# A change to a kernel

A Trainium2 kernel in Tile. Each change is traced through the code before it is run; then its result is given, and at the end why.

## The inputs

From the reference program:

~~~python
D_MODEL = 1024
BATCH = 1
SEQ = 512
DEPTH = 4
CHUNK = 64
N_MIXERS = 3
N_GLA = (DEPTH + 2) // 3
N_MLA = (DEPTH + 1) // 3
N_CONV = DEPTH // 3
ALPHA = (2 * DEPTH) ** 0.25
BETA = (8 * DEPTH) ** -0.25
LN_EPS = 1e-5
RMS_EPS = 1e-6
PLE_DIM = 256
D_FF = 4 * D_MODEL
MAX_OFFSET = 4096
GLA_HEADS = 4
GLA_DK = D_MODEL // 2 // GLA_HEADS
GLA_DV = D_MODEL // GLA_HEADS
GLA_GATE_RANK = 16
GLA_TAU = 16.0
GLA_HK = GLA_HEADS * GLA_DK
GLA_HV = GLA_HEADS * GLA_DV
GLA_SPLITS = [GLA_HK, 2 * GLA_HK, 2 * GLA_HK + GLA_HV, 2 * GLA_HK + GLA_HV + D_MODEL]
GLA_IN = 2 * GLA_HK + GLA_HV + D_MODEL + GLA_GATE_RANK
MLA_HEADS = 8
MLA_NOPE = 128
MLA_ROPE = 64
MLA_V = 128
MLA_Q_RANK = 256
MLA_KV_RANK = 256
MLA_IN = MLA_Q_RANK + MLA_KV_RANK + MLA_ROPE
ROPE_BASE = 10000.0
Q_BLOCK = 128
CONV_WIDTH = 3
kernel_name = 'hybrid_gla_mla_shortconv_deepnorm_trunk'
~~~

The reference program's inputs, by name, type and shape:

~~~text
x: float32 [1, 512, 1024]
p: float32 [4, 1, 512, 256]
positions: int32 [1, 512]
gla_w_in: float32 [2, 1024, 3088]
gla_w_gate_up: float32 [2, 16, 512]
gla_b_gate: float32 [2, 512]
gla_norm_g: float32 [2, 256]
gla_w_out: float32 [2, 1024, 1024]
mla_w_in: float32 [1, 1024, 576]
mla_q_norm: float32 [1, 256]
mla_kv_norm: float32 [1, 256]
mla_w_uq: float32 [1, 256, 1536]
mla_w_ukv: float32 [1, 256, 2048]
mla_w_out: float32 [1, 1024, 1024]
conv_w_in: float32 [1, 1024, 3072]
conv_w: float32 [1, 3, 1024]
conv_w_out: float32 [1, 1024, 1024]
ln_g: float32 [4, 2, 1024]
ln_b: float32 [4, 2, 1024]
mlp_w1: float32 [4, 1024, 4096]
mlp_w2: float32 [4, 4096, 1024]
ple_w_gate: float32 [4, 1024, 1024]
ple_w_proj: float32 [4, 256, 1024]
~~~

## The kernel

This version passes the check below.

~~~python
import math
from contextlib import ExitStack
import numpy as np
import concourse.bass as bass
import concourse.tile as tile
from concourse import mybir
from concourse._compat import with_exitstack
F32 = mybir.dt.float32
F32R = mybir.dt.float32r
I32 = mybir.dt.int32
AF = mybir.ActivationFunctionType
ALU = mybir.AluOpType
AX = mybir.AxisListType
ENG = mybir.EngineType
P = 128
T = 512
NT = T // P
D = 1024
KB = D // P
DEPTH = 4
ALPHA = (2 * DEPTH) ** 0.25
LN_EPS = 1e-5
RMS_EPS = 1e-6
GH = 4
TAU = 16.0
AHEAD = 1
LEVELS = (64, 32, 16, 8, 4, 2, 1)
MH = 8
NEG = -1.0e30
MAGIC = 12582912.0
PIECE = 512
def _pieces(x, bits, n):
    out = []
    for _ in range(n - 1):
        s = 2.0 ** (bits - 1 - math.floor(math.log2(abs(x))))
        c = math.floor(x * s) / s
        out.append(c)
        x -= c
    out.append(float(np.float32(x)))
    return out
@with_exitstack
def trunk(ctx: ExitStack, tc: tile.TileContext, I: dict, out: bass.AP, layers=range(DEPTH)):
    nc = tc.nc
    V, A, G, PE, SP = nc.vector, nc.scalar, nc.gpsimd, nc.tensor, nc.sync
    wraw = ctx.enter_context(tc.tile_pool(name="wraw", bufs=2))
    wspl = ctx.enter_context(tc.tile_pool(name="wspl", bufs=4))
    r8 = ctx.enter_context(tc.tile_pool(name="r8", bufs=10))
    xnp = ctx.enter_context(tc.tile_pool(name="xnp", bufs=4))
    t2 = ctx.enter_context(tc.tile_pool(name="t2", bufs=8))
    gbp = ctx.enter_context(tc.tile_pool(name="gbp", bufs=1))
    cp = ctx.enter_context(tc.tile_pool(name="cp", bufs=1))
    sm = ctx.enter_context(tc.tile_pool(name="sm", bufs=2))
    pp = ctx.enter_context(tc.tile_pool(name="pp", bufs=8, space=bass.MemoryType.PSUM))
    dp = ctx.enter_context(tc.tile_pool(name="dp", bufs=2, space=bass.MemoryType.DRAM))
    ctx.enter_context(tc.manual_schedule(engines={ENG.PE}))
    cnt = [0]
    def nm(s):
        cnt[0] += 1
        return f"{s}_{cnt[0]}"
    def ring(shape, dt=F32):
        return r8.tile(shape, dt, tag="r8", name=nm("r"))
    def tmp(dt=F32, shape=(P, T)):
        return t2.tile(list(shape), dt, tag="t2", name=nm("t"))
    def bank():
        return pp.tile([P, T], F32, tag="ps", name=nm("ps"))
    def small(n, tag, bufs=2):
        return sm.tile([P, n], F32, tag=tag, name=nm(tag), bufs=bufs)
    def f(ap):
        return ap.bitcast(F32)
    def split(h, l, src, pre=None):
        A.copy(h, src)
        return V.tensor_tensor(out=l, in0=src, in1=f(h), op=ALU.subtract)
    def wload(ap, n=2048):
        raw = wraw.tile([P, 2048], F32, tag="raw", name=nm("raw"))
        h = wspl.tile([P, 2048], F32R, tag="wh", name=nm("wh"))
        l = wspl.tile([P, 2048], F32R, tag="wl", name=nm("wl"))
        SP.dma_start(raw[:, :n], ap)
        for c in range(0, n, PIECE):
            split(h[:, c : c + PIECE], l[:, c : c + PIECE], raw[:, c : c + PIECE])
        return h, l
    def v3(pair, c):
        return tuple(t.rearrange("p (k c) -> p k c", c=c) for t in pair)
    def mm3(o, a, b, start, stop):
        (ah, al), (bh, bl) = a, b
        PE.matmul(o, ah, bh, start=start, stop=False)
        PE.matmul(o, ah, bl, start=False, stop=False)
        PE.matmul(o, al, bh, start=False, stop=stop)
    ident = cp.tile([P, P], F32, tag="ident", name="ident")
    masks = cp.tile([P, len(LEVELS) + 1, P], I32, tag="masks", name="masks")
    ones = cp.tile([P, P], F32R, tag="ones", name="ones")
    nhalf = cp.tile([P, 4], F32, tag="nhalf", name="nhalf")
    bgate = cp.tile([P, 2, 4], F32, tag="bgate", name="bgate")
    normg = cp.tile([P, 2, 2], F32, tag="normg", name="normg")
    convw = cp.tile([P, 3, KB], F32, tag="convw", name="convw")
    freq = cp.tile([P, 2], F32, tag="freq", name="freq")
    perm = cp.tile([P, P], F32R, tag="perm", name="perm")
    def load_constants():
        V.memset(nhalf, -0.5)
        V.memset(f(ones), 1.0)
        praw = tmp()[:, :P]
        for t, n in ((bgate, "gla_bg"), (ident, "c_ident"), (masks, "c_masks"), (normg, "gla_ng"), (convw, "conv_w"),
                     (freq, "c_freq"), (praw, "c_perm")):
            SP.dma_start(t, I[n])
        A.copy(perm, praw)
    pend = []
    def flush(n=None):
        k = len(pend) if n is None else min(n, len(pend))
        for _ in range(k):
            pend.pop(0)()
    def rstd_of(dst, src, n, scale, eps):
        V.tensor_scalar(out=dst, in0=src, scalar1=scale, scalar2=eps, op0=ALU.mult, op1=ALU.add)
        G.tensor_tensor(out=dst, in0=dst, in1=nhalf[:, :n], op=ALU.pow)
    def ln_half(z, st, hf):
        V.bn_stats(st[:, 6 * hf : 6 * hf + 6], z[:, hf * 512 : hf * 512 + 512])
    def ln_apply(z, st, gb):
        mv = small(2, "mv")
        V.bn_aggr(mv, st.rearrange("p (a b) -> p a b", b=6))
        rs = small(1, "rs")
        rstd_of(rs, mv[:, 1:2], 1, 1.0, LN_EPS)
        V.scalar_tensor_tensor(out=z, in0=z, scalar=mv[:, 0:1], in1=gb[:, 0, :], op0=ALU.subtract, op1=ALU.mult)
        V.scalar_tensor_tensor(out=z, in0=z, scalar=rs, in1=gb[:, 1, :], op0=ALU.mult, op1=ALU.add)
    def ln_tr(t, z, xh, xl):
        for c in range(2):
            ps = bank().rearrange("p (k q) -> p k q", q=P)
            for k in range(4):
                PE.transpose(ps[:, k, :], z[:, (c * 4 + k) * P : (c * 4 + k + 1) * P], ident)
            sl = slice(t * P, t * P + P)
            split(xh[c][:, :, sl], xl[c][:, :, sl], ps)
    def new_xT():
        xh = [ring([P, 4, T], F32R) for _ in range(2)]
        xl = [ring([P, 4, T], F32R) for _ in range(2)]
        return xh, xl
    def load_gb(i, j):
        gb = gbp.tile([P, 2, D], F32, tag="gb", name=nm("gb"))
        SP.dma_start(gb[:, 0, :], I["ln_g"][2 * i + j : 2 * i + j + 1, :].broadcast_to([P, D]))
        SP.dma_start(gb[:, 1, :], I["ln_b"][2 * i + j : 2 * i + j + 1, :].broadcast_to([P, D]))
        return gb
    def xk(x, k, sl=slice(None)):
        xh, xl = x
        return xh[k // 4][:, k % 4, sl], xl[k // 4][:, k % 4, sl]
    def stat_group(w, cb, x, nk=KB, sl=slice(None), o=None, hooks={}):
        ps = bank() if o is None else o
        for k in range(nk):
            if k in hooks:
                hooks[k]()
            c = slice(cb * P, cb * P + P)
            mm3(ps[:, sl], (w[0][:, k, c], w[1][:, k, c]), xk(x, k, sl), k == 0, k == nk - 1)
        return ps
    def nat_group(lhs, ws, t, hooks={}):
        ps = bank()
        n = len(ws) * 4
        for k in range(n):
            if k in hooks:
                hooks[k]()
            w = ws[k // 4]
            mm3(ps, lhs(k, t), (w[0][:, k % 4, :], w[1][:, k % 4, :]), k == 0, k == n - 1)
        return ps
    def add_norm(lhs, unit, xn, gb, scaled, pre=None):
        sts = [small(12, f"st{t}", 1) for t in range(NT)]
        new = []
        for hf in range(2):
            ws = [v3(wload(unit(hf, c)), 512) for c in range(2)]
            for t in range(NT):
                hk = pre(t) if hf == 0 and pre else {}
                if hf == 1 and t >= 2:
                    new = new or [new_xT()]
                    hk = {5: lambda t=t: ln_tr(t - 2, xn[t - 2], *new[0])}
                ps = nat_group(lhs, ws, t, hk)
                z = xn[t][:, hf * 512 : hf * 512 + 512]
                if scaled:
                    V.scalar_tensor_tensor(out=z, in0=z, scalar=ALPHA, in1=ps, op0=ALU.mult, op1=ALU.add)
                else:
                    V.tensor_tensor(out=z, in0=z, in1=ps, op=ALU.add)
                ln_half(xn[t], sts[t], hf)
                if hf == 1:
                    ln_apply(xn[t], sts[t], gb)
        return new[0]
    def out_proj(i, lhs, wname, j, xn, pre=None):
        return add_norm(lhs, lambda hf, c: I[wname][j, hf, c], xn, load_gb(i, 0), True, pre)
    def mlp(i, x, xn):
        def hidden_out(ps, hh, hl, fb):
            r = tmp()
            A.activation(r, ps, AF.Relu)
            A.activation(r, r, AF.Square)
            split(hh[:, fb, :], hl[:, fb, :], r)
        hid = {}
        def up(g):
            ws = [v3(wload(I["mlp_w1"][i, 2 * g + u]), 256) for u in range(2)]
            hh, hl = ring([P, 4, T], F32R), ring([P, 4, T], F32R)
            hid[g] = (hh, hl)
            if g > 0:
                for fb in range(4):
                    hidden_out(stat_group(ws[fb // 2], fb % 2, x), hh, hl, fb)
                return
            pss = [bank() for _ in range(4)]
            for half in range(2):
                for fb in range(4):
                    hk = {}
                    if half == 0 and fb in (1, 3):
                        hk = {2: lambda t=2 + fb // 2: ln_tr(t, xn[t], *x)}
                    stat_group(ws[fb // 2], fb % 2, x, sl=slice(half * 256, half * 256 + 256), o=pss[fb], hooks=hk)
                    if half == 1:
                        hidden_out(pss[fb], hh, hl, fb)
        def lhs_of(g):
            hs = [hid.pop(2 * g), hid.pop(2 * g + 1)]
            def lhs(k, t):
                s = slice(t * P, t * P + P)
                return tuple(h[:, k % 4, s] for h in hs[k // 4])
            return lhs
        def down(g):
            lhs = lhs_of(g)
            for hf in range(2):
                ws = [v3(wload(I["mlp_w2"][i, hf, 2 * g + c]), 512) for c in range(2)]
                for t in range(NT):
                    ps = nat_group(lhs, ws, t)
                    z = xn[t][:, hf * 512 : hf * 512 + 512]
                    if g == 0:
                        V.scalar_tensor_tensor(out=z, in0=z, scalar=ALPHA, in1=ps, op0=ALU.mult, op1=ALU.add)
                    else:
                        V.tensor_tensor(out=z, in0=z, in1=ps, op=ALU.add)
        up(0)
        up(1)
        for g in range(3):
            up(2 * g + 2)
            down(g)
            up(2 * g + 3)
        return add_norm(lhs_of(3), lambda hf, c: I["mlp_w2"][i, hf, 6 + c], xn, load_gb(i, 1), False)
    def ple(i, x, xn, last):
        pT = v3(wload(I["pT"][i], 1024), 512)
        wp = v3(wload(I["ple_proj"][i]), 1024)
        proj = [ring([P, 4, T]) for _ in range(2)]
        for db in range(KB):
            ps = bank()
            for k in range(2):
                c = slice(db * P, db * P + P)
                mm3(ps, (wp[0][:, k, c], wp[1][:, k, c]), (pT[0][:, k, :], pT[1][:, k, :]), k == 0, k == 1)
            A.copy(proj[db // 4][:, db % 4, :], ps)
            if db == 1:
                ln_tr(2, xn[2], *x)
            if db == 5:
                ln_tr(3, xn[3], *x)
        if not last:
            nh, nl = new_xT()
            xd = dp.tile([T, D], F32, tag="xd", name=nm("xd"))
        else:
            nh = nl = xd = None
        ins = None
        for db in range(KB):
            if db % 2 == 0:
                wg = v3(wload(I["ple_gate"][i, db // 2]), 256)
            xh, xl = xk(x, db)
            xs = tmp()
            V.tensor_tensor(out=xs, in0=f(xh), in1=f(xl), op=ALU.add)
            sg = tmp()
            if last and db == KB - 1:
                ps = bank()
                for q in range(2):
                    sl = slice(256 * q, 256 * q + 256)
                    stat_group(wg, db % 2, x, sl=sl, o=ps)
                for q in range(2):
                    sl = slice(256 * q, 256 * q + 256)
                    A.activation(sg[:, sl], ps[:, sl], AF.Sigmoid)
                    V.tensor_tensor(out=sg[:, sl], in0=sg[:, sl], in1=proj[db // 4][:, db % 4, sl], op=ALU.mult)
                    V.tensor_tensor(out=sg[:, sl], in0=sg[:, sl], in1=xs[:, sl], op=ALU.add)
                    SP.dma_start(out[db * P : db * P + P, sl], sg[:, sl])
                continue
            ps = stat_group(wg, db % 2, x)
            A.activation(sg, ps, AF.Sigmoid)
            V.tensor_tensor(out=sg, in0=sg, in1=proj[db // 4][:, db % 4, :], op=ALU.mult)
            V.tensor_tensor(out=sg, in0=sg, in1=xs, op=ALU.add)
            if last:
                SP.dma_start(out[db * P : db * P + P, :], sg)
                continue
            ins = split(nh[db // 4][:, db % 4, :], nl[db // 4][:, db % 4, :], sg)
            def back(sg=sg, db=db):
                ps = bank().rearrange("p (t q) -> p t q", q=P)
                for t in range(NT):
                    PE.transpose(ps[:, t, :], sg[:, t * P : t * P + P], ident)
                o = tmp()
                o3 = o.rearrange("p (t q) -> p t q", q=P)
                A.copy(o3, ps)
                SP.dma_start(xd.rearrange("(t p) d -> p t d", p=P)[:, :, db * P : db * P + P], o3)
            pend.append(back)
            if len(pend) > 2:
                flush(1)
        return (nh, nl), xd, ins
    def load_xn(xd, after):
        xn = []
        with tc.issue_after(after.ins):
            for t in range(NT):
                z = xnp.tile([P, D], F32, tag="xn", name=nm("xn"))
                A.dma_start(z, xd[t * P : t * P + P, :])
                xn.append(z)
        return xn
    def gla(i, j, x, xd, first=None):
        em, exps = [], []
        k4, q4, T4 = ring([P, GH, T]), ring([P, GH, T]), ring([P, GH, T])
        def load(name, u):
            return v3(wload(I[name][j, u]), 256)
        w = load("gla_k", 0) if first is None else v3(first[:2], 256)
        pss = [bank(), bank()]
        for k in range(KB):
            for h in range(2):
                c = slice(h * P, h * P + P)
                mm3(pss[h], (w[0][:, k, c], w[1][:, k, c]), xk(x, k), k == 0, k == KB - 1)
        for h in range(2):
            A.copy(k4[:, h, :], pss[h])
        if first is None:
            graw = wraw.tile([P, 2048], F32, tag="raw", name=nm("raw"))
            SP.dma_start(graw[:, :1536], I["gla_g"][j])
        else:
            graw = first[2]
        gs = wspl.tile([P, 2048], F32R, tag="wh", name=nm("wh"))
        ul = wspl.tile([P, 2048], F32R, tag="wl", name=nm("wl"))
        r32, s32 = (w[:, :1024].rearrange("p (n c) -> p n c", c=32) for w in (graw, gs))
        A.copy(s32[:, :, 0:16], r32[:, :, 0:16])
        V.tensor_tensor(out=s32[:, :, 16:32], in0=r32[:, :, 16:32], in1=f(s32[:, :, 0:16]), op=ALU.subtract)
        uc = slice(1024, 1536)
        A.copy(gs[0:64, uc], graw[0:64, uc])
        A.copy(ul[64:128, uc], graw[64:128, uc])
        V.tensor_tensor(out=gs[64:128, uc], in0=graw[64:128, uc], in1=f(ul[64:128, uc]), op=ALU.subtract)
        ps = bank()
        g8 = gs[:, :1024].rearrange("p (k c) -> p k c", c=P)
        for k in range(KB):
            xh, xl = xk(x, k)
            PE.matmul(ps, g8[:, k, :], xh, start=k == 0, stop=False)
            PE.matmul(ps, g8[:, k, :], xl, start=False, stop=k == KB - 1)
        gm = tmp(F32R)
        A.copy(gm, ps)
        for r0 in (32, 96):
            rows = slice(r0, r0 + 32)
            V.tensor_tensor(out=gm[rows], in0=ps[rows], in1=f(gm[rows]), op=ALU.subtract)
        flush()
        def gate_logs():
            for hh in range(GH):
                z = bank()
                c = slice(1024 + hh * P, 1024 + hh * P + P)
                PE.matmul(z, gs[:, c], gm, start=True, stop=True)
                b = bgate[:, j, hh : hh + 1]
                e = tmp()
                A.activation(e, z, AF.Abs, bias=b)
                m = tmp()
                V.tensor_scalar(out=m, in0=z, scalar1=b, scalar2=0.0, op0=ALU.add, op1=ALU.min)
                last = A.activation(e, e, AF.Exp, scale=-1.0)
                em.append((e, m))
            with tc.issue_after(last.ins):
                for hh, (e, m) in enumerate(em):
                    last = A.activation(e, e, AF.Ln, bias=1.0)
                    V.tensor_tensor(out=m, in0=m, in1=e, op=ALU.subtract)
                    for t in range(NT):
                        s = slice(t * P, t * P + P)
                        V.tensor_tensor_scan(T4[:, hh, s], f(ones), m[:, s], 0.0, ALU.mult, ALU.add)
            exps.append(last)
        w = load("gla_k", 1)
        if first is not None:
            load_constants()
        for cb in range(2):
            A.copy(k4[:, 2 + cb, :], stat_group(w, cb, x))
            if cb == 0:
                gate_logs()
        Pd = ring([P, GH, NT, P])
        St = [ring([P, 2, 3, 256]) for _ in range(2)]
        def act_exp(o, a):
            with tc.issue_after(exps[0].ins):
                exps.append(A.activation(o, a, AF.Exp, scale=1.0 / TAU))
        def tt(ap, t):
            return ap[:, t * P : t * P + P]
        def bank3():
            return bank().rearrange("p (t q) -> p t q", q=P)
        def single(h, mi, factors):
            e = []
            def prep():
                hl = tmp(F32R), tmp(F32R)
                split(*hl, factors())
                e.extend(hl)
            def mm():
                ps = bank()
                for n, m in enumerate(e):
                    PE.matmul(ps, ones, m, start=n == 0, stop=n == 1)
                keep(h, mi, ps.rearrange("p (t q) -> p t q", q=P))
            return prep, mm
        def keep(h, mi, ps):
            V.copy_predicated(Pd[:, h], masks[:, mi, :].unsqueeze(1).broadcast_to([P, NT, P]), ps)
        def own(h):
            def factors():
                y = tmp()
                V.tensor_tensor(out=y, in0=q4[:, h, :], in1=k4[:, h, :], op=ALU.mult)
                return y
            return single(h, len(LEVELS), factors)
        def neighbour(h):
            def factors():
                e = tmp()[:, : T // 2]
                y = tmp()
                t2v, k2v, y2v = (a.rearrange("p (n c) -> p n c", c=2) for a in (T4[:, h, :], k4[:, h, :], y))
                G.tensor_tensor(out=e, in0=t2v[:, :, 1], in1=t2v[:, :, 0], op=ALU.subtract)
                act_exp(e, e)
                for c in range(2):
                    V.tensor_tensor(out=y2v[:, :, c], in0=k2v[:, :, 1 - c], in1=e, op=ALU.mult)
                V.tensor_tensor(out=y, in0=y, in1=q4[:, h, :], op=ALU.mult)
                return y
            return single(h, len(LEVELS) - 1, factors)
        def level(h, li):
            e = []
            def prep():
                b = LEVELS[li]
                nb = T // (2 * b)
                d = tmp()
                tv = T4[:, h, :].rearrange("p (n c b) -> p n c b", c=2, b=b)
                dv = d.rearrange("p (n c b) -> p n c b", c=2, b=b)
                ref = tv[:, :, 0, b - 1 : b].broadcast_to([P, nb, b])
                G.tensor_tensor(out=dv[:, :, 0, :], in0=ref, in1=tv[:, :, 0, :], op=ALU.subtract)
                G.tensor_tensor(out=dv[:, :, 1, :], in0=tv[:, :, 1, :], in1=ref, op=ALU.subtract)
                act_exp(d, d)
                kE = tmp()
                V.tensor_tensor(out=kE, in0=k4[:, h, :], in1=d, op=ALU.mult)
                qE = tmp()
                (G if li % 2 else V).tensor_tensor(out=qE, in0=q4[:, h, :], in1=d, op=ALU.mult)
                e.extend((kE, qE))
            def mm():
                ps = bank3()
                for t in range(NT):
                    PE.matmul(ps[:, t, :], tt(e[0], t), tt(e[1], t), start=True, stop=True)
                if li:
                    keep(h, li, ps)
                else:
                    A.copy(Pd[:, h], ps)
                    G.memset(Pd[64:128, h, :, 0:64], 0.0)
            return prep, mm
        def inter(h):
            e = {}
            def prep():
                e["g"] = small(3, "gend")
                t3 = T4[:, h, :].rearrange("p (t q) -> p t q", q=P)[:, 0:3, :]
                act_exp(e["g"], t3[:, :, P - 1])
                d = e["d"] = tmp()[:, : 3 * P]
                G.tensor_tensor(out=d.rearrange("p (t q) -> p t q", q=P),
                                in0=t3[:, :, P - 1 : P].broadcast_to([P, 3, P]), in1=t3, op=ALU.subtract)
                act_exp(d, d)
                V.tensor_tensor(out=d, in0=k4[:, h, : 3 * P], in1=d, op=ALU.mult)
            def turn():
                ps = bank()
                for t in range(3):
                    PE.transpose(tt(ps, t), tt(e["d"], t), ident)
                kI = e["k"] = tmp()[:, : 3 * P]
                A.copy(kI, ps[:, : 3 * P])
            def mm():
                st = St[h // 2][:, h % 2]
                for n in range(2):
                    ps = bank()
                    os = [(t, ps[:, t % 2 * 256 : t % 2 * 256 + 256]) for t in range(2 * n, min(2 * n + 2, 3))]
                    for t, o in os:
                        PE.matmul(o, tt(e["k"], t), v[t][:, h * 256 : h * 256 + 256], start=True, stop=True)
                    for t, o in os:
                        if t == 0:
                            A.copy(st[:, 0, :], o)
                        else:
                            V.scalar_tensor_tensor(out=st[:, t, :], in0=st[:, t - 1, :], scalar=e["g"][:, t : t + 1],
                                                   in1=o, op0=ALU.mult, op1=ALU.add)
            return [(prep, turn), (lambda: None, mm)]
        def q_in(h):
            def prep():
                eT = tmp()
                act_exp(eT, T4[:, h, :])
                V.tensor_tensor(out=q4[:, h, :], in0=q4[:, h, :], in1=eT, op=ALU.mult)
            return (lambda: None), prep
        items = []
        for h in range(GH):
            mine = [level(h, li) for li in range(len(LEVELS) - 1)] + [neighbour(h), own(h)]
            more = [(inter(h - 1), (2, 5))] if 0 < h < 3 else [(inter(2), (1, 3)), (inter(3), (4, 6))] if h == 3 else []
            for n, m in enumerate(mine):
                items.append(m)
                items += [it[at.index(n)] for it, at in more if n in at]
            items.append(q_in(h))
        prepped, done, groups = [0], [0], [0]
        def step(last=False):
            groups[0] += 1
            while done[0] < len(items) and (last or done[0] * 17 < groups[0] * len(items)):
                while prepped[0] < min(done[0] + 1 + AHEAD, len(items)):
                    items[prepped[0]][0]()
                    prepped[0] += 1
                items[done[0]][1]()
                done[0] += 1
        for u in range(2):
            w = load("gla_q", u)
            for cb in range(2):
                h = 2 * u + cb
                A.mul(q4[:, h, :], stat_group(w, cb, x), 128.0 ** -0.5)
                if h >= 2:
                    step()
        v = [xnp.tile([P, D], F32, tag="xn", name=nm("v")) for _ in range(NT)]
        for hf in range(2):
            ws = [v3(wload(I["gla_v"][j, hf, c]), 512) for c in range(2)]
            for t in range(NT):
                ps = nat_group(lambda k, t: xk(x, k, slice(t * P, t * P + P)), ws, t)
                vi = A.copy(v[t][:, hf * 512 : hf * 512 + 512], ps)
                step()
        r = [ring([P, 4, T]) for _ in range(2)]
        for u in range(4):
            w = load("gla_r", u)
            for cb in range(2):
                b = 2 * u + cb
                A.copy(r[b // 4][:, b % 4, :], stat_group(w, cb, x))
                step()
        step(True)
        for b in range(KB):
            rb = r[b // 4][:, b % 4, :]
            with tc.issue_after(exps[-1].ins):
                A.activation(rb, rb, AF.Silu)
            V.tensor_scalar(out=rb, in0=rb, scalar1=normg[:, j, b % 2 : b % 2 + 1], scalar2=None, op0=ALU.mult)
        if xd is None:
            xd = I["x"]
        xn = load_xn(xd, vi)
        oT = [None] * NT
        osc = {}
        def pv(t):
            ss = small(4, "ss")
            pss = []
            osc[t] = [tmp(), tmp()]
            for hp in range(2):
                ps = bank()
                pss.append(ps)
                for hh in range(2):
                    h = 2 * hp + hh
                    o = ps[:, hh * 256 : hh * 256 + 256]
                    if t:
                        PE.matmul(o, q4[:, h, t * P : t * P + P], St[hp][:, hh, t - 1, :], start=True, stop=False)
                    PE.matmul(o, Pd[:, h, t, :], v[t][:, h * 256 : h * 256 + 256], start=t == 0, stop=True)
                for hh in range(2):
                    h = 2 * hp + hh
                    o = ps[:, hh * 256 : hh * 256 + 256]
                    c = slice(hh * 256, hh * 256 + 256)
                    A.activation(osc[t][hp][:, c], o, AF.Square, accum_out=ss[:, h : h + 1])
            rs = small(4, "rs4")
            rstd_of(rs, ss, 4, 1.0 / 256, RMS_EPS)
            for hp in range(2):
                o = osc[t][hp]
                for hh in range(2):
                    h = 2 * hp + hh
                    c = slice(hh * 256, hh * 256 + 256)
                    V.tensor_scalar(out=o[:, c], in0=pss[hp][:, c], scalar1=rs[:, h : h + 1], scalar2=None, op0=ALU.mult)
        def gate(t):
            oT[t] = ring([P, 2, KB, P], F32R)
            for c in range(2):
                ps = bank().rearrange("p (k q) -> p k q", q=P)
                for k in range(4):
                    PE.transpose(ps[:, k, :], osc[t][c][:, k * P : k * P + P], ident)
                y = tmp()
                y3 = y.rearrange("p (k q) -> p k q", q=P)
                V.tensor_tensor(out=y3, in0=ps, in1=r[c][:, :, t * P : t * P + P], op=ALU.mult)
                split(oT[t][:, 0, c * 4 : c * 4 + 4, :], oT[t][:, 1, c * 4 : c * 4 + 4, :], y3)
        def pre(t):
            if t == 0:
                pv(0)
                pv(1)
                pv(2)
                gate(0)
                pv(3)
                gate(1)
                return {4: lambda: gate(2)}
            return {4: lambda: gate(3)} if t == 1 else {}
        return out_proj(i, lambda k, t: (oT[t][:, 0, k, :], oT[t][:, 1, k, :]), "gla_out", j, xn, pre), xn
    def mla(i, x, xd, dep):
        gq = gbp.tile([P, 2, D], F32, tag="gb", name=nm("gq"))
        gain = gq[:, 0, 0:512]
        SP.dma_start(gq[:, 0, 0:512], I["mla_gain"][0:1, :].broadcast_to([P, 512]))
        posi = gq[:, 0, 512:1024].bitcast(I32)
        SP.dma_start(posi, I["pos"].broadcast_to([P, T]))
        misc = ring([P, 2, T])
        COS, SIN = misc[:, 0, :], misc[:, 1, :]
        ws = [v3(wload(I["mla_c"][c]), 512) for c in range(2)]
        cn = []
        cT = (ring([P, 4, T], F32R), ring([P, 4, T], F32R))
        def c_tr(t):
            ps = bank().rearrange("p (k q) -> p k q", q=P)
            for k in range(4):
                PE.transpose(ps[:, k, :], cn[t][:, k * P : k * P + P], ident)
            sl = slice(t * P, t * P + P)
            split(cT[0][:, :, sl], cT[1][:, :, sl], ps)
        for t in range(NT):
            hk = {6: lambda t=t: c_tr(t - 1)} if t else {5: flush}
            ps = nat_group(lambda k, t: xk(x, k, slice(t * P, t * P + P)), ws, t, hk)
            ss = small(2, "ss2")
            o = tmp()
            for c in range(2):
                cc = slice(c * 256, c * 256 + 256)
                sq = A.activation(o[:, cc], ps[:, cc], AF.Square, accum_out=ss[:, c : c + 1])
            rs = small(2, "rs2")
            rstd_of(rs, ss, 2, 1.0 / 256, RMS_EPS)
            for c in range(2):
                cc = slice(c * 256, c * 256 + 256)
                V.scalar_tensor_tensor(out=o[:, cc], in0=ps[:, cc], scalar=rs[:, c : c + 1], in1=gain[:, cc],
                                       op0=ALU.mult, op1=ALU.mult)
            cn.append(o)
        wk = v3(wload(I["mla_kr"], 1024), 128)
        ps_kr = stat_group(wk, 0, x, hooks={6: lambda: c_tr(3)})
        with tc.issue_after(dep.ins):
            V.tensor_copy(SIN, posi)
            V.tensor_scalar(out=SIN, in0=SIN, scalar1=freq[:, 0:1], scalar2=None, op0=ALU.mult)
            V.tensor_scalar(out=COS, in0=SIN, scalar1=1.0 / (2 * math.pi), scalar2=MAGIC, op0=ALU.mult, op1=ALU.add)
            V.tensor_scalar(out=COS, in0=COS, scalar1=MAGIC, scalar2=None, op0=ALU.subtract)
            for c in _pieces(2 * math.pi, 8, 4):
                V.scalar_tensor_tensor(out=SIN, in0=COS, scalar=-c, in1=SIN, op0=ALU.mult, op1=ALU.add)
            tp = float(np.float32(2 * math.pi))
            pi = float(np.nextafter(np.float32(math.pi), np.float32(0)))
            V.tensor_scalar(out=COS, in0=SIN, scalar1=pi, scalar2=-tp, op0=ALU.is_gt, op1=ALU.mult)
            V.tensor_tensor(out=SIN, in0=SIN, in1=COS, op=ALU.add)
            V.tensor_scalar(out=COS, in0=SIN, scalar1=-pi, scalar2=tp, op0=ALU.is_lt, op1=ALU.mult)
            V.tensor_tensor(out=SIN, in0=SIN, in1=COS, op=ALU.add)
            V.tensor_scalar(out=SIN, in0=SIN, scalar1=pi, scalar2=-pi, op0=ALU.min, op1=ALU.max)
            V.scalar_tensor_tensor(out=COS, in0=SIN, scalar=-1.0, in1=SIN, op0=ALU.mult, op1=ALU.max)
            V.tensor_scalar(out=COS, in0=COS, scalar1=-1.0, scalar2=math.pi / 2, op0=ALU.mult, op1=ALU.add)
            with tc.issue_after(sq.ins):
                A.activation(COS, COS, AF.Sin)
                A.activation(SIN, SIN, AF.Sin)
            V.tensor_scalar(out=SIN, in0=SIN, scalar1=freq[:, 1:2], scalar2=None, op0=ALU.mult)
        def rope(put, ps, scale):
            h, l, y = tmp(F32R), tmp(F32R), tmp()
            A.mul(h, ps, scale)
            V.scalar_tensor_tensor(out=l, in0=ps, scalar=scale, in1=f(h), op0=ALU.mult, op1=ALU.subtract)
            V.scalar_tensor_tensor(out=y, in0=ps, scalar=scale, in1=COS, op0=ALU.mult, op1=ALU.mult)
            def fin():
                sw = bank()
                PE.matmul(sw, perm, h, start=True, stop=False)
                PE.matmul(sw, perm, l, start=False, stop=True)
                z = tmp()
                V.tensor_tensor(out=z, in0=sw, in1=SIN, op=ALU.mult)
                V.tensor_tensor(out=y, in0=y, in1=z, op=ALU.add)
                put(y)
            pend.append(fin)
        kr = ring([P, 2, T], F32R)
        rope(lambda y: split(kr[:, 0, :], kr[:, 1, :], y), ps_kr, 1.0)
        def lat_group(w, cb, b0):
            ps = bank()
            for k in range(2):
                c = slice(cb * P, cb * P + P)
                mm3(ps, (w[0][:, k, c], w[1][:, k, c]), (cT[0][:, b0 + k, :], cT[1][:, b0 + k, :]), k == 0, k == 1)
            return ps
        wv = v3(wload(I["mla_uv"]), 1024)
        v = [xnp.tile([P, D], F32, tag="xn", name=nm("v")) for _ in range(NT)]
        def values(t):
            for hf in range(2):
                ps = bank()
                for k in range(2):
                    c = slice(hf * 512, hf * 512 + 512)
                    s = slice(t * P, t * P + P)
                    mm3(ps, (cT[0][:, 2 + k, s], cT[1][:, 2 + k, s]), (wv[0][:, k, c], wv[1][:, k, c]), k == 0, k == 1)
                dst = v[t][:, hf * 512 : hf * 512 + 512]
                vi = A.copy(dst, ps)
            return vi
        for t in range(NT - 1):
            values(t)
            if t == 1:
                flush()
        qs = 192.0 ** -0.5
        qr = ring([P, 4, T], F32R), ring([P, 4, T], F32R)
        wr = v3(wload(I["mla_uqr"], 1024), 512)
        top, low = slice(0, 64), slice(64, 128)
        def q_rope(b):
            even, odd = (qr[b // 2][:, 2 * (b % 2) + e, :] for e in range(2))
            def put(y):
                x = tmp(F32R)
                A.copy(even[top], y[top])
                A.copy(x[low], y[low])
                V.tensor_tensor(out=x[top], in0=y[top], in1=f(even[top]), op=ALU.subtract)
                V.tensor_tensor(out=odd[low], in0=y[low], in1=f(x[low]), op=ALU.subtract)
                G.dma_start(even[low], x[top])
                G.dma_start(odd[top], x[low])
            rope(put, lat_group(wr, b, 0), qs)
        q_rope(0)
        wq = v3(wload(I["mla_uqn"]), 1024)
        wk = v3(wload(I["mla_uk"]), 1024)
        prob, probT, obank, heads = {}, {}, {}, {}
        def head(h):
            qk = heads[h] = ring([P, 4, T], F32R)
            ps = lat_group(wq, h, 0)
            A.mul(qk[:, 0, :], ps, qs)
            V.scalar_tensor_tensor(out=qk[:, 1, :], in0=ps, scalar=qs, in1=f(qk[:, 0, :]), op0=ALU.mult, op1=ALU.subtract)
            split(qk[:, 2, :], qk[:, 3, :], lat_group(wk, h, 2))
        def score(h, t):
            ps = bank()
            n = (t + 1) * P
            sl = slice(t * P, t * P + P)
            qk = heads[h]
            mm3(ps[:, :n], (qk[:, 0, sl], qk[:, 1, sl]), (qk[:, 2, :n], qk[:, 3, :n]), True, False)
            for p in range(2):
                PE.matmul(ps[:, :n], qr[h // 4][:, h % 4, sl], kr[:, p, :n], start=False, stop=p == 1)
            V.memset(ps[0:64, n - 64 : n], NEG)
            mx = small(1, "mx", 4)
            V.tensor_reduce(out=mx, in_=ps[:, :n], axis=AX.X, op=ALU.max, negate=True)
            e = tmp()
            sme = small(1, "sme", 4)
            A.activation(e[:, :n], ps[:, :n], AF.Exp, bias=mx, accum_out=sme)
            V.reciprocal(sme, sme)
            V.tensor_scalar(out=e[:, :n], in0=e[:, :n], scalar1=sme, scalar2=None, op0=ALU.mult)
            prob[h, t] = e
        items = [(h, t) for h in range(MH) for t in range(NT)]
        head(0)
        flush()
        head(1)
        for n in range(3):
            score(*items[n])
        vi = values(NT - 1)
        head(2)
        xn = load_xn(xd, vi)
        oT = {}
        def ptr(h, t):
            e = prob.pop((h, t))
            ps = bank()
            for s in range(t + 1):
                PE.transpose(ps[:, s * P : s * P + P], e[:, s * P : s * P + P], ident)
            pt = tmp()
            n = (t + 1) * P
            if t % 2:
                A.copy(pt[:, :n], ps[:, :n])
            else:
                V.tensor_copy(pt[:, :n], ps[:, :n])
            probT[h, t] = pt
        def pvm(h, t):
            if t == 0:
                obank[h] = bank()
            o = obank[h]
            pt = probT.pop((h, t))
            for s in range(t + 1):
                PE.matmul(o[:, t * P : t * P + P], v[s][:, h * P : h * P + P], pt[:, s * P : s * P + P],
                          start=s == 0, stop=s == t)
            if t == NT - 1:
                if h % 2 == 0:
                    oT[h // 2] = ring([P, 4, T], F32R)
                split(oT[h // 2][:, h % 2, :], oT[h // 2][:, 2 + h % 2, :], obank.pop(h))
        def advance(n):
            if n < len(items):
                score(*items[n])
                if n % NT == 3 and 2 < n // NT + 2 < MH:
                    head(n // NT + 2)
                if n % 8 == 4 and n // 8 < 3:
                    q_rope(n // 8 + 1)
                if n % 8 == 6:
                    flush()
            if 0 <= n - 3 < len(items):
                ptr(*items[n - 3])
            if 0 <= n - 5 < len(items):
                pvm(*items[n - 5])
        for n in range(3, len(items) + 2):
            advance(n)
        def pre(t):
            return {n + 1: lambda n=n: advance(len(items) + 2 + n) for n in range(3)} if t == 0 else {}
        def lhs(k, t):
            s = slice(t * P, t * P + P)
            return oT[k // 2][:, k % 2, s], oT[k // 2][:, 2 + k % 2, s]
        return out_proj(i, lhs, "mla_out", 0, xn, pre), xn
    def conv(i, x, xd):
        oT = []
        xn = None
        for u in range(4):
            wc = [v3(wload(I["conv_in"][s, u]), 256) for s in range(1)]
            if u % 2 == 0:
                oT.append((ring([P, 4, T], F32R), ring([P, 4, T], F32R)))
            ct, zt = [], []
            for cb in range(2):
                ps = stat_group(wc[0], cb, x)
                c = tmp()
                ci = A.copy(c, ps)
                ct.append(c)
                flush()
            wu = v3(wload(I["conv_in"][1, u]), 256)
            for cb in range(2):
                b = 2 * u + cb
                ps = stat_group(wu, cb, x)
                y = ct[cb]
                V.tensor_tensor(out=y, in0=y, in1=ps, op=ALU.mult)
                z = tmp()
                V.tensor_scalar(out=z, in0=y, scalar1=convw[:, 2, b : b + 1], scalar2=None, op0=ALU.mult)
                for d in (1, 2):
                    V.scalar_tensor_tensor(out=z[:, d:], in0=y[:, : T - d], scalar=convw[:, 2 - d, b : b + 1],
                                           in1=z[:, d:], op0=ALU.mult, op1=ALU.add)
                zt.append(z)
            wb = v3(wload(I["conv_in"][2, u]), 256)
            for cb in range(2):
                b = 2 * u + cb
                ps = stat_group(wb, cb, x)
                z = zt[cb]
                V.tensor_tensor(out=z, in0=z, in1=ps, op=ALU.mult)
                split(oT[b // 4][0][:, b % 4, :], oT[b // 4][1][:, b % 4, :], z)
            if u == 2:
                xn = load_xn(xd, ci)
        def lhs(k, t):
            s = slice(t * P, t * P + P)
            return oT[k // 4][0][:, k % 4, s], oT[k // 4][1][:, k % 4, s]
        return out_proj(i, lhs, "conv_out", 0, xn), xn
    x = new_xT()
    first = wraw.tile([P, 2048], F32, tag="raw", name="raw_first")
    fh = wspl.tile([P, 2048], F32R, tag="wh", name="wh_first")
    fl = wspl.tile([P, 2048], F32R, tag="wl", name="wl_first")
    raws = [tmp() for _ in range(KB)]
    for k0, k1 in ((0, 1), (1, 2), (2, 4), (4, 6), (6, 8)):
        c = slice(256 * k0, 256 * k1)
        SP.dma_start(first[:, c], I["gla_k"][0, 0][:, c])
        split(fh[:, c], fl[:, c], first[:, c])
        for k in range(k0, k1):
            SP.dma_start(raws[k], I["xT"][k // 4][:, k % 4 * T : k % 4 * T + T])
        for k in range(k0, k1):
            split(x[0][k // 4][:, k % 4, :], x[1][k // 4][:, k % 4, :], raws[k])
    graw = wraw.tile([P, 2048], F32, tag="raw", name="raw_gate")
    SP.dma_start(graw[:, :1536], I["gla_g"][0])
    xd, dep = None, None
    layers = list(layers)
    for i in layers:
        if i % 3 == 0:
            xln, xn = gla(i, i // 3, x, xd if xd is not None else I["x"], (fh, fl, graw) if i == 0 else None)
        elif i % 3 == 1:
            xln, xn = mla(i, x, xd if xd is not None else I["x"], dep)
        else:
            xln, xn = conv(i, x, xd if xd is not None else I["x"])
        x2 = mlp(i, xln, xn)
        x, xd, dep = ple(i, x2, xn, i == layers[-1])
def _stat(w, cols=256):
    w = np.asarray(w)
    k, n = w.shape
    return w.reshape(k // P, P, n // cols, cols).transpose(2, 1, 0, 3).reshape(n // cols, P, -1)
def _mov(w):
    w = np.asarray(w)
    k, n = w.shape
    return w.reshape(k // 512, 4, P, n // 512, 512).transpose(3, 0, 2, 1, 4).reshape(n // 512, k // 512, P, 2048)
def _kblk(w):
    w = np.asarray(w)
    k, n = w.shape
    return w.reshape(k // P, P, n).transpose(1, 0, 2).reshape(P, -1)
def _layout(a):
    a = {k: np.asarray(v) for k, v in a.items()}
    o = {}
    x = a["x"][0]
    o["x"] = x
    o["xT"] = x.T.reshape(2, 4, P, T).transpose(0, 2, 1, 3).reshape(2, P, 2048)
    o["pT"] = np.stack([_kblk(p[0].T) for p in a["p"]])
    o["pos"] = a["positions"]
    gi = a["gla_w_in"]
    o["gla_q"] = np.stack([_stat(w[:, 0:512]) for w in gi])
    o["gla_k"] = np.stack([_stat(w[:, 512:1024]) for w in gi])
    o["gla_v"] = np.stack([_mov(w[:, 1024:2048]) for w in gi])
    o["gla_r"] = np.stack([_stat(w[:, 2048:3072]) for w in gi])
    g = []
    for w, up in zip(gi, a["gla_w_gate_up"]):
        g.append(np.concatenate([_kblk(np.tile(w[:, 3072:3088], (1, 8))), np.tile(up, (8, 1))], axis=1))
    o["gla_g"] = np.stack(g)
    o["gla_bg"] = a["gla_b_gate"].reshape(2, 4, P).transpose(2, 0, 1)
    o["gla_ng"] = a["gla_norm_g"].reshape(2, 2, P).transpose(2, 0, 1)
    o["gla_out"] = np.stack([_mov(w) for w in a["gla_w_out"]])
    mi = a["mla_w_in"][0]
    o["mla_c"] = _mov(mi[:, 0:512])[0]
    o["mla_kr"] = _kblk(np.tile(mi[:, 512:576], (1, 2)))
    o["mla_gain"] = np.concatenate([a["mla_q_norm"], a["mla_kv_norm"]], axis=1)
    uq = a["mla_w_uq"][0].reshape(256, MH, 192)
    o["mla_uqn"] = _kblk(uq[:, :, :128].reshape(256, 1024))
    o["mla_uqr"] = _kblk(uq[:, :, 128:].reshape(256, 512))
    ukv = a["mla_w_ukv"][0].reshape(256, MH, 256)
    o["mla_uk"] = _kblk(ukv[:, :, :128].reshape(256, 1024))
    o["mla_uv"] = _kblk(ukv[:, :, 128:].reshape(256, 1024))
    o["mla_out"] = np.stack([_mov(w) for w in a["mla_w_out"]])
    ci = a["conv_w_in"][0]
    o["conv_in"] = np.stack([_stat(ci[:, 1024:2048]), _stat(ci[:, 2048:3072]), _stat(ci[:, 0:1024])])
    o["conv_w"] = a["conv_w"][0].reshape(3, KB, P).transpose(2, 0, 1)
    o["conv_out"] = np.stack([_mov(w) for w in a["conv_w_out"]])
    o["ln_g"] = a["ln_g"].reshape(8, D)
    o["ln_b"] = a["ln_b"].reshape(8, D)
    o["mlp_w1"] = np.stack([_stat(w) for w in a["mlp_w1"]])
    o["mlp_w2"] = np.stack([_mov(w) for w in a["mlp_w2"]])
    o["ple_gate"] = np.stack([_stat(w) for w in a["ple_w_gate"]])
    o["ple_proj"] = np.stack([_kblk(w) for w in a["ple_w_proj"]])
    o.update(_consts())
    return {k: np.ascontiguousarray(v) for k, v in o.items()}
def _consts():
    o = {"c_ident": np.eye(P, dtype=np.float32)}
    s, t = np.meshgrid(np.arange(P), np.arange(P), indexing="ij")
    m = np.zeros((P, len(LEVELS) + 1, P), np.int32)
    m[:, -1, :] = s == t
    for n, b in enumerate(LEVELS):
        pair = (s // (2 * b) == t // (2 * b)) & (s // b != t // b)
        m[:, n, :] = pair & (s < t) if b == 64 else pair
    o["c_masks"] = m
    j = np.arange(P)
    inv = (10000.0 ** (-np.arange(32) * 2.0 / 64)).astype(np.float32)
    o["c_freq"] = np.stack([inv[j % 32], np.where(j % 64 < 32, -1.0, 1.0)], axis=1).astype(np.float32)
    pm = np.zeros((P, P), np.float32)
    pm[j ^ 32, j] = 1.0
    o["c_perm"] = pm
    return o
def build(nc, arrays, layers=range(DEPTH)):
    I = {}
    for name, a in arrays.items():
        I[name] = nc.dram_tensor(f"in_{name}", a.shape, mybir.dt.from_np(a.dtype), kind="ExternalInput").ap()
    out = nc.dram_tensor("out_0_dram", (D, T), F32, kind="ExternalOutput").ap()
    with tile.TileContext(nc) as tc:
        trunk(tc, I, out, layers)
def kernel(**inputs):
    import concourse.bacc as bacc
    from concourse.bass_utils import run_bass_kernel_spmd
    nc = bacc.Bacc("TRN2", target_bir_lowering=False, num_devices=1)
    arrays = _layout(inputs)
    build(nc, arrays)
    r = run_bass_kernel_spmd(nc, [{f"in_{k}": v for k, v in arrays.items()}], core_ids=[0])
    return np.ascontiguousarray(r.results[0]["out_0_dram"].T).reshape(1, T, D)
~~~

## The check

Each version is built for the chip and then run in the instruction-level simulator with its race detector on. The run must end, and the outputs must be finite and agree with the reference within bounds. A version can fail by a data race, a semaphore race, a deadlock, NaN or inf, wrong values, a read of memory that it has not written, or a refusal by the build. The simulator fills memory that was never written with NaN and refuses most reads of bytes that still belong to an earlier tile. Tile gives a tile its slot at its first write; tiles of one tag take their slots in the order in which the code first writes them, while other ready work may be reordered; a deadlock over slots is found when the kernel is built.

## Change 1, to the kernel above

~~~diff
--- before.py
+++ after.py
@@ -24,6 +24,7 @@
 GH = 4
 TAU = 16.0
 AHEAD = 1
+Q0, Q1 = 0, 2
 LEVELS = (64, 32, 16, 8, 4, 2, 1)
 MH = 8
 NEG = -1.0e30
@@ -647,10 +648,6 @@
                 dst = v[t][:, hf * 512 : hf * 512 + 512]
                 vi = A.copy(dst, ps)
             return vi
-        for t in range(NT - 1):
-            values(t)
-            if t == 1:
-                flush()
         qs = 192.0 ** -0.5
         qr = ring([P, 4, T], F32R), ring([P, 4, T], F32R)
         wr = v3(wload(I["mla_uqr"], 1024), 512)
@@ -666,7 +663,12 @@
                 G.dma_start(even[low], x[top])
                 G.dma_start(odd[top], x[low])
             rope(put, lat_group(wr, b, 0), qs)
+        values(0)
+        values(1)
+        flush()
         q_rope(0)
+        values(2)
+        flush()
         wq = v3(wload(I["mla_uqn"]), 1024)
         wk = v3(wload(I["mla_uk"]), 1024)
         prob, probT, obank, heads = {}, {}, {}, {}
@@ -695,11 +697,10 @@
             prob[h, t] = e
         items = [(h, t) for h in range(MH) for t in range(NT)]
         head(0)
-        flush()
         head(1)
+        vi = values(NT - 1)
         for n in range(3):
             score(*items[n])
-        vi = values(NT - 1)
         head(2)
         xn = load_xn(xd, vi)
         oT = {}
@@ -732,9 +733,9 @@
                 score(*items[n])
                 if n % NT == 3 and 2 < n // NT + 2 < MH:
                     head(n // NT + 2)
-                if n % 8 == 4 and n // 8 < 3:
+                if n % 8 == Q0 and n // 8 < 3:
                     q_rope(n // 8 + 1)
-                if n % 8 == 6:
+                if n % 8 == Q1:
                     flush()
             if 0 <= n - 3 < len(items):
                 ptr(*items[n - 3])
~~~

### Trace

1. Hunks in order.
 - Constants: `Q0, Q1 = 0, 2` are new names, plain integers.
 - First `mla` hunk: removes the loop that ran `values(0)`, `values(1)`, a flush and `values(2)`, ahead of `qr` and `wr`. It touches `v` (tag "xn"), PSUM tag "ps" and the `pend` list.
 - Second `mla` hunk: `values(0)`, `values(1)`, `flush()` now stand before `q_rope(0)`, with `values(2)` and `flush()` after it.
 - Third: the flush between `head(0)` and `head(1)` goes; `vi = values(NT - 1)` moves ahead of the three first scores.
 - Fourth: in `advance`, the residues 4 and 6 become `Q0` = 0 and `Q1` = 2.

2. Names. `Q0` and `Q1` are module constants and no parameter or local in `trunk` or `mla` shadows them; `q_rope`, `qr` and `qs` are distinct names. `values`, `wv`, `v` and `cT` are all defined above the moved calls. This closes on the definitions `wv = v3(wload(I["mla_uv"]), 1024)` and `def values(t)`.

3. The moved `values` calls. Does any `v[s]` miss its write before `pvm`? `values(0)`, `(1)`, `(2)` are called before the heads and `values(3)` before `score(*items[0])`. The first `pvm` is at n = 5, on item 0. All four tiles are written by then, both halves each, by `vi = A.copy(dst, ps)`. Only the interval shortens; no reader is moved ahead.

4. Weight slots. `wspl` has four buffers per tag. The loads come in the order kr weights, `wv`, `wr`, `wq`, `wk`. The kr weights are read for the last time by `ps_kr`, before all of these moved lines, so the fifth load can take their slot. `wv`, `wr`, `wq` and `wk` then fill four slots. Loading `wr` ahead of the values changes nothing in the order of first writes. No cycle here.

5. `pend` at the start. `rope` for `kr` appends one `fin`. The flush after `values(1)` runs it, so `kr` is written by `split(kr[:, 0, :], kr[:, 1, :], y)`. `q_rope(0)` appends one more, run by the flush after `values(2)`. Its `put` writes `even` and `odd` for b = 0: `qr[0][:, 0, :]` and `qr[0][:, 1, :]`, halves by compute and halves by `G.dma_start`. Heads 0 and 1 are therefore covered before the first score. In tag "t2" one rope holds three tiles, plus `z` and `x` in `fin`; that is within eight.

6. Now the schedule of the other ropes. The loop is `for n in range(3, len(items) + 2): advance(n)`, with 32 items, so n runs 3 to 33; `advance` is also called later from `pre` with n = 34, 35, 36. The condition is `if n % 8 == Q0 and n // 8 < 3: q_rope(n // 8 + 1)`.
 - With the old residue 4: n = 4 gives `q_rope(1)`, n = 12 gives `q_rope(2)`, n = 20 gives `q_rope(3)`.
 - With residue 0: n = 0 would give `q_rope(1)`, but items 0, 1 and 2 are issued by `for n in range(3): score(*items[n])`, which does not go through `advance`. The first hit is n = 8, with 8 // 8 + 1 = 2, so `q_rope(2)`. Next n = 16 gives `q_rope(3)`. At n = 24 the quotient is 3 and the guard fails.
 So is `q_rope(1)` called anywhere else? The only other call printed is `q_rope(0)`. It is not called.

7. What `q_rope(1)` would have written: with b = 1, `qr[b // 2][:, 2 * (b % 2) + e, :]` is `qr[0][:, 2, :]` and `qr[0][:, 3, :]`. No other rope covers these: b = 0 writes planes 0 and 1 of `qr[0]`; b = 2 writes planes 0 and 1 of `qr[1]`; b = 3 writes planes 2 and 3 of `qr[1]`. `ring` returns a tile without clearing it, and there is no memset on `qr`.

8. Who reads them: `score(h, t)` has `PE.matmul(ps[:, :n], qr[h // 4][:, h % 4, sl], kr[:, p, :n], ...)`. For h = 2 it reads `qr[0][:, 2, sl]`; for h = 3, `qr[0][:, 3, sl]`. Item n = 8 is (2, 0), so `advance(8)` issues the first such read, as the stationary operand. `qr[0]` already owns its slot through the writes for heads 0 and 1, so the read is not held back for want of a slot; it simply has no producer. Those bytes in the r8 slot belonged to an earlier ring tile (ten slots were cycled through layer 0), so the simulator's refusal of bytes still belonging to an earlier tile applies. Had they been untouched they would be NaN, which is the same kind of read.

9. The remaining ropes. `q_rope(2)` at n = 8 is flushed at n = 10 and head 4 begins at n = 16: in time. `q_rope(3)` at n = 16 is flushed at n = 18, head 6 begins at n = 24: in time. The spacing of two between rope and flush equals the old one, so "t2" holds the rope's tiles over the same number of scores.

10. Ring slots. `qr[1]` now takes its first write at n = 10 rather than 14, before `head(4)` at n = 11. Live tiles at n = 11: `misc`, two `cT`, `kr`, `qr[0]`, `qr[1]`, `oT[0]` (first written at n = 8 for item 3), head 2 just finishing, head 3, head 4: ten against ten slots. Head 2's last score is item 11, issued before `head(4)` in the same call, so even its slot can be freed. Could this stop the kernel earlier? No tile here waits on a later one. The later `oT[1]` at n = 16 follows the release of head 3 at n = 15. No deadlock appears.

11. `vi` is earlier, so `load_xn(xd, vi)` has an earlier anchor on the Activation queue. The call's place in the code is still after `head(2)`, and its "xn" tiles still need the slots of `v`, whose readers are the `pvm` matmuls. The lines show no new cycle. PSUM use per `values` call is one bank at a time, released by its copy.

12. Weighing. Layer 0 does not use the altered lines, so layer 1 is met first. The only certain fault is the missing `q_rope(1)`: heads 2 and 3 multiply rope planes that nothing wrote. It occurs on every schedule, at the score of (2, 0). NaN or wrong scores would only be consequences of that read. The forecast is a failure by a read of memory not written for this tile.

Verdict before the run: it reads memory that it has not written, or goes out of bounds (chance of passing: 3 in 100).

### Result

The version read memory that it had not written, or went out of bounds.

~~~text
RuntimeError: Attempt to read data for sbuf tensor r_703_5219 (id: 510) accessed memory that's potentially conflicting with
  - r_568_4357 (line 62, id: 419)
~~~

## Trying a fix

Steps 6 to 8 found this fault. The message's `r_703_5219` is likely `qr[0]`; `r_568_4357` (line 62, `ring`) is likely the slot's earlier tile. The repair must supply residue 0's hit at n = 0 and its flush at n = 2, in the three-score loop.

~~~diff
--- before.py
+++ after.py
@@ -702,4 +702,8 @@
         for n in range(3):
             score(*items[n])
+            if n == Q0:
+                q_rope(1)
+            if n == Q1:
+                flush()
         head(2)
         xn = load_xn(xd, vi)
~~~

Planes 2 and 3 of `qr[0]` are now produced after item 2, before item 8 reads them. In "t2", three probability tiles, the rope's three and `z` with `x` make eight; the next probability can wait on `h`, whose last reader stands earlier in the PE order. The ring needs ten of ten slots at `head(4)`, and head 2's final scores precede it. A slot deadlock or a race hidden by the first stop remains possible, but passing is likely. Chance of passing: 85 in 100.

The patched version passed the check.

The pass confirms that calling and flushing `q_rope(1)` before `advance(8)` cures the fault, and that no deadlock over slots follows; the patched version was not run on a chip. The residues and moved `values` calls stay, though no run tested those hunks alone. Given up is a first score run free of rope work. The word "must" in the repair's plan was too strict about the place: the call could also stand right after `q_rope(0)`, whose next `flush()` would run both, though that placing was not run.

## Why change 1 failed

The deciding rule, no read of bytes still belonging to an earlier tile, is the checker's; the missing write comes from the code. A slot gained through planes 0 and 1 does not make planes 2 and 3 written. In the earlier passing kernel the residue 4 hit n = 4, which protected these lines. A chip would be harmed too (not run): heads 2 and 3 would score with stale bytes.

The trace in hindsight. The forecast was right. Step 6 decided it, by running the residues from n = 3, and steps 7 and 8 followed the missing planes to their reader. Two side steps are false. Step 3 says "Only the interval shortens": that holds for `values(0)` to `values(2)`, but `values(NT - 1)` moved ahead of three scores, so its interval to `pvm` grows. Step 11 says "one bank at a time": `values` calls `bank()` twice, and nothing shown orders the second group behind the first copy, so two banks can be held. The first result settles that the build raised no deadlock, as step 10 held, and the patched version's pass bears that out with the rope restored. The trace named no second fault, and the run showed none.

To carry over. When a modulo trigger's residue is changed, list its hits from the loop's real first index and check that every block still gets its producer call, and any part of it that is deferred to a later flush, before its first reader, because iterations issued outside the loop never reach the trigger.
